# A change to a kernel

A Trainium2 kernel in raw Bass for eight cores. Each change is traced through the code before it is run; then its result is given, and at the end why.

## The reference

~~~python
import jax, jax.numpy as jnp
from jax import lax
D_MODEL = 1024
BATCH = 8
SEQ = 4096
DEPTH = 2
D_MIX = D_MODEL
D_A = D_MIX // 2
D_B = D_MIX - D_A
CHUNK = 128
H_A = 4
HD_A = D_A // H_A
H_B = 4
HD_B = D_B // H_B
CONV_W = 31
D_FF = 4 * D_MODEL
IN_COLS = 2 * D_A + 2 * D_B
EPS = 1e-6
def rms_norm(x, g):
    xf = x.astype(jnp.float32)
    y = xf * lax.rsqrt(jnp.mean(xf * xf, axis=-1, keepdims=True) + EPS)
    return (y * g.astype(jnp.float32)).astype(x.dtype)
def layer_norm(x, g, b):
    xf = x.astype(jnp.float32)
    mu = jnp.mean(xf, axis=-1, keepdims=True)
    var = jnp.mean(jnp.square(xf - mu), axis=-1, keepdims=True)
    y = (xf - mu) * lax.rsqrt(var + EPS)
    return (y * g.astype(jnp.float32) + b.astype(jnp.float32)).astype(x.dtype)
def spatial_gating(u_a, v_a, ln_g, ln_b, w_s, b_s):
    bsz, seq, _ = u_a.shape
    u = jax.nn.gelu(u_a, approximate=False)
    v = layer_norm(jax.nn.gelu(v_a, approximate=False), ln_g, ln_b)
    v = v.reshape(bsz, seq // CHUNK, CHUNK, H_A, HD_A)
    mask = jnp.tril(jnp.ones((CHUNK, CHUNK), dtype=w_s.dtype))
    w = w_s * mask[None]
    mixed = jnp.einsum('hts,bcshd->bcthd', w, v)
    mixed = mixed + jnp.transpose(b_s)[None, None, :, :, None]
    return u * mixed.reshape(bsz, seq, D_A)
def conformer_conv(val_b, gate_b, conv_w, conv_b, ln_g, ln_b):
    bsz, seq, _ = val_b.shape
    g = val_b * jax.nn.sigmoid(gate_b)
    c = lax.conv_general_dilated(
        g, conv_w[:, None, :].astype(g.dtype),
        window_strides=(1,), padding=[(CONV_W - 1, 0)],
        dimension_numbers=('NWC', 'WIO', 'NWC'),
        feature_group_count=D_B)
    c = c + conv_b
    c = layer_norm(c.reshape(bsz, seq, H_B, HD_B),
                   ln_g.reshape(H_B, HD_B), ln_b.reshape(H_B, HD_B))
    return jax.nn.silu(c).reshape(bsz, seq, D_B)
def setup_inputs(seed: int = 0) -> dict:
    key = jax.random.key(seed)
    ks = jax.random.split(key, 20)
    f32 = jnp.float32
    nrm = lambda k, shape, scale: jax.random.normal(k, shape, f32) * scale
    return {
        "x": jax.random.normal(ks[0], (BATCH, SEQ, D_MODEL), f32),
        "norm1_g": 1.0 + nrm(ks[1], (DEPTH, D_MODEL), 0.05),
        "w_in": nrm(ks[2], (DEPTH, D_MODEL, IN_COLS), D_MODEL ** -0.5),
        "sgu_ln_g": 1.0 + nrm(ks[3], (DEPTH, D_A), 0.05),
        "sgu_ln_b": nrm(ks[4], (DEPTH, D_A), 0.02),
        "sgu_w": nrm(ks[5], (DEPTH, H_A, CHUNK, CHUNK), CHUNK ** -0.5),
        "sgu_b": 1.0 + nrm(ks[6], (DEPTH, H_A, CHUNK), 0.1),
        "conv_w": nrm(ks[7], (DEPTH, CONV_W, D_B), CONV_W ** -0.5),
        "conv_b": nrm(ks[8], (DEPTH, D_B), 0.02),
        "conv_ln_g": 1.0 + nrm(ks[9], (DEPTH, D_B), 0.05),
        "conv_ln_b": nrm(ks[10], (DEPTH, D_B), 0.02),
        "w_out": nrm(ks[11], (DEPTH, D_MIX, D_MODEL), D_MIX ** -0.5),
        "norm2_g": 1.0 + nrm(ks[12], (DEPTH, D_MODEL), 0.05),
        "w_ff1": nrm(ks[13], (DEPTH, D_MODEL, D_FF), D_MODEL ** -0.5),
        "w_ff2": nrm(ks[14], (DEPTH, D_FF, D_MODEL), D_FF ** -0.5),
        "final_g": 1.0 + nrm(ks[15], (D_MODEL,), 0.05),
    }
def reference(x, norm1_g, w_in, sgu_ln_g, sgu_ln_b, sgu_w, sgu_b, conv_w, conv_b,
              conv_ln_g, conv_ln_b, w_out, norm2_g, w_ff1, w_ff2, final_g):
    for l in range(DEPTH):
        h = rms_norm(x, norm1_g[l])
        proj = jnp.einsum('bsd,dc->bsc', h, w_in[l])
        u_a = proj[..., :D_A]
        v_a = proj[..., D_A:2 * D_A]
        val_b = proj[..., 2 * D_A:2 * D_A + D_B]
        gate_b = proj[..., 2 * D_A + D_B:]
        a_out = spatial_gating(u_a, v_a, sgu_ln_g[l], sgu_ln_b[l], sgu_w[l], sgu_b[l])
        b_out = conformer_conv(val_b, gate_b, conv_w[l], conv_b[l],
                               conv_ln_g[l], conv_ln_b[l])
        mix = jnp.concatenate([a_out, b_out], axis=-1)
        x = x + jnp.einsum('bsc,cd->bsd', mix, w_out[l])
        h = rms_norm(x, norm2_g[l])
        f = jnp.square(jax.nn.relu(jnp.einsum('bsd,df->bsf', h, w_ff1[l])))
        x = x + jnp.einsum('bsf,fd->bsd', f, w_ff2[l])
    return rms_norm(x, final_g)
~~~

## The kernel

This version passes the check below. Parts that the changes do not touch are left out, as marked.

~~~python
import numpy as np
from contextlib import ExitStack
import concourse.bass as bass
import concourse.mybir as mybir
from concourse.bass_utils import run_bass_kernel_spmd
F32 = mybir.dt.float32
BF16 = mybir.dt.bfloat16
AF = mybir.ActivationFunctionType
ALU = mybir.AluOpType
AX = mybir.AxisListType
D = 1024
T = 4096
# ... lines 13 to 27 left out
LI = 2
# ... lines 29 to 56 left out
def following(na, nb):
    out = [[] for _ in range(na)]
    ia = ib = 0
    while ia < na or ib < nb:
        if ib >= nb or (ia < na and ia * nb <= ib * na):
# ... lines 62 to 83 left out
    def wait_ge(self, kind, *key):
        v = self.counts.known.get((kind,) + key)
        if v is None:
            assert not self.counts.known, (kind,) + key
            return
        if self.seen.get(kind, 0) < v:
            self.engine.wait_ge(self.counts.sem(kind), v)
            self.seen[kind] = v
def build_once(known):
# ... lines 93 to 104 left out
    wbd = nc.dram_tensor("wbd", [LI, NFILL, 128, 4096], BF16, kind="Internal").ap()
# ... lines 106 to 112 left out
    U = sb("U", [128, 4, TB], BF16)
# ... lines 114 to 150 left out
    PT = F_f32[:, 0:NPT]
    NJF = F_f32[:, NPT:NPT + 128]
    def gv(tc):
        return F_f32[:, tc * 512:(tc + 1) * 512]
    def cc_buf(gi):
        return (MIX_f32[:, 0:1024], MIX_f32[:, 1024:2048], SIGf, NSDf)[gi]
    def tsl(tt):
        return slice(tt * 512, (tt + 1) * 512)
    def chunks(ap):
        return ap.rearrange("p (c j m) -> p c j m", c=4, j=PH)
    def phases(ap):
        return ap.rearrange("p j (c m) -> p c j m", c=4)
    def mixv(kc, tt):
        return MIX[:, kc, :].rearrange("p (j m) -> p j m", j=PH)[:, :, tt * 128:(tt + 1) * 128]
    def pvc(off, i):
        return PV[:, off + i: off + i + 1]
    def xs(dc, tt):
        return X[:, dc, tsl(tt)]
    def ms(dc, tt):
        return MIX_f32[:, dc * 512:(dc + 1) * 512]
    def sqbuf(name, dc):
        return X2[:, dc, :] if name == "u" else VN[:, dc, :]
    def sqfirst(name):
        flat = (U if name == "u" else VN)[:].rearrange("p a b -> p (a b)")
        return flat[:, 0:1024].bitcast(F32)
    SQ_F32 = SQ[:].rearrange("p a b -> p (a b)").bitcast(F32)
# ... lines 177 to 183 stand in the diff
    def mean_ap(gi):
        return RT[:, gi // 2, (gi % 2) * NM:(gi % 2 + 1) * NM]
    relu_slots = [SIG[:, 0, :], SIG[:, 1, :], RT[:, 0, :], RT[:, 1, :]]
    NL = LI * NB
    def place(i):
        return i // LI, i % LI
    def is_last(i):
        return i % LI == LI - 1
    def has_more(i):
        return is_last(i) and i + 1 < NL
    def carry_of(i):
        if i == 0:
            return []
        if i % LI:
            return [("ss1", 1), ("h1", 8)]
        return [("fs", 1), ("fx", 10), ("xr", 8)]
    def expand(parts):
        return [(n, k) for n, c in parts for k in range(c)]
    def tensor_program():
        pe, on = nc.tensor, Waits(nc.tensor, C)
        emptied = {}
        turn = {"banks": [0, 1, 2, 3, 4, 5], "k": 0}
        def set_banks(banks):
            turn["banks"], turn["k"] = banks, 0
        def next_bank():
            b = turn["banks"][turn["k"] % len(turn["banks"])]
# ... lines 210 to 215 left out
        def weights_in(i, *fill):
            if i == 0 and fill[0] == "wi" and fill[1] >= 2:
                return
            if fill[0] == "tap":
                if i >= LI:
# ... lines 221 to 223 left out
        def norm_sum(i, n, tt, buf):
            b = 6 + tt
            claim(b, "ln", i, n, tt)
            first = NADD if added(i, n) else 0
            for dc in range(first, 8):
                if dc == first and first:
                    on.wait_ge("sqadd", i, n, tt, NADD)
                else:
                    on.wait_ge("sq", i, n, tt, dc)
                mm = pe.matmul(bank(b), lhsT=ONESB[:], rhs=sqbuf(buf, dc), start=(dc == first), stop=(dc == 7))
            mm.then_inc(*C.tick("ss", i, n, tt))
        def gated(i, tt, gi):
            sv, sg = slot_of(i, "wi", 2), slot_of(i, "wi", 3)
            weights_in(i, "wi", 2)
            weights_in(i, "wi", 3)
            bv = next_bank()
            claim(bv, "glu", i, tt, gi)
            for dc in range(8):
                on.wait_ge("h", i, "n1", tt, dc)
                pe.matmul(bank(bv), lhsT=W[:, sv, dc, gi * 128:(gi + 1) * 128], rhs=H[:, dc, tsl(tt)],
                          start=(dc == 0), stop=(dc == 7))
            bg = next_bank()
            claim(bg, "tanh", i, tt, gi)
            for dc in range(8):
                mm = pe.matmul(bank(bg), lhsT=W[:, sg, dc, gi * 128:(gi + 1) * 128], rhs=H[:, dc, tsl(tt)],
                               start=(dc == 0), stop=(dc == 7))
            mm.then_inc(*C.tick("proj", i, tt, gi))
# ... lines 251 to 264 stand in the diff
                    if dc == 7:
                        mm.then_inc(*C.tick("proj", 0, tt, gi))
        def v_mm(i, tc):
            s = slot_of(i, "wi", 1)
            weights_in(i, "wi", 1)
            b = V_BANK[tc]
            claim(b, "gv", i, tc)
            for dc in range(8):
                on.wait_ge("h", i, "n1", tc // 4, dc)
                mm = pe.matmul(bank(b), lhsT=H[:, dc, tc * 128:(tc + 1) * 128], rhs=W[:, s, dc, :],
                               start=(dc == 0), stop=(dc == 7))
            mm.then_inc(*C.tick("v", i, tc))
        def u_mm(i, cc, tt):
            s = slot_of(i, "wi", 0)
            weights_in(i, "wi", 0)
            b = U_BANK[cc][tt]
            claim(b, "ug", i, cc, tt)
            for dc in range(8):
                mm = pe.matmul(bank(b), lhsT=W[:, s, dc, cc * 128:(cc + 1) * 128], rhs=H[:, dc, tsl(tt)],
                               start=(dc == 0), stop=(dc == 7))
            mm.then_inc(*C.tick("u", i, cc, tt))
        def conv_mm(i, gi):
            l = i % LI
            tapf = tapflat(slot_of(i, "tap", gi))
            weights_in(i, "tap", gi)
            on.wait_ge("spread%d" % gi, i)
            on.wait_ge("halo", i)
            b0 = 4 + 2 * (gi % 2)
            for a in range(PH):
# ... lines 294 to 296 left out
                if i < LI:
                    on.wait_ge("taps", i, gi, a)
# ... lines 299 to 320 left out
        def sgu_mm(i, h, cg):
            l = i % LI
# ... lines 323 to 343 left out
        def wout_whole(i, tt, dco):
            b = next_bank()
            claim(b, "xo", i, tt, dco)
            wout_mm(i, tt, dco, b, range(8))
        def ff1_mm(i, q, tt, hc):
# ... lines 349 to 352 left out
            ff1_bank[(i, q, tt, hc)] = b
            for dc in range(8):
                on.wait_ge("h", i, "n2", tt, dc)
                mm = pe.matmul(bank(b), lhsT=W[:, s, dc, (hc % 4) * 128:(hc % 4 + 1) * 128], rhs=H[:, dc, tsl(tt)],
                               start=(dc == 0), stop=(dc == 7))
            mm.then_inc(*C.tick("ff1", i, q, tt, hc))
        def ff2_mm(i, q, tt, dco):
            s = slot_of(i, "w2", q, dco // 4)
            weights_in(i, "w2", q, dco // 4)
            b = next_bank()
            claim(b, "xf", i, q, tt, dco)
            ff2_bank[(i, q, tt, dco)] = b
            for hc in range(8):
                on.wait_ge("f", i, q, tt, hc)
                mm = pe.matmul(bank(b), lhsT=W[:, s, hc, (dco % 4) * 128:(dco % 4 + 1) * 128], rhs=Fb[:, tt, hc, :],
                               start=(hc == 0), stop=(hc == 7))
            mm.then_inc(*C.tick("ff2", i, q, tt, dco))
        on.wait_ge("sel")
        claim(0, "jones")
        pe.matmul(bank(0)[:, 0:128], lhsT=SEL[:], rhs=SEL[:], start=True, stop=True).then_inc(*C.tick("selmm"))
        on.wait_ge("ones")
        norm_sum(0, "n1", 0, "u")
        for i in range(NL):
            more, last = has_more(i), is_last(i)
            set_banks([0, 1, 2, 3, 4, 5])
            carry = expand(carry_of(i))
# ... lines 379 to 384 stand in the diff
                for k in fol[gi]:
                    if carry[k][0] == "ss1":
                        norm_sum(i, "n1", 1, "u")
                    if carry[k][0] == "fs":
                        norm_sum(i - 1, "nf", 1, "v")
            for gi in range(4):
                gated(i, 1, gi)
            if i == 0:
                on.wait_ge("cbs")
                on.wait_ge("njf")
                claim(2, "cbc")
                pe.matmul(bank(2)[:, 0:8], lhsT=NJF, rhs=CBS[:], start=True, stop=True).then_inc(*C.tick("cbm"))
                on.wait_ge("wm")
                for hf in range(2):
                    claim(6 + hf, "add")
                    pe.matmul(bank(6 + hf), lhsT=ONESB[:], rhs=WM[:, hf * 4:hf * 4 + 4, :].rearrange("p a t -> p (a t)"),
                              start=True, stop=True).then_inc(*C.tick("wsum", hf))
            if i < LI:
                on.wait_ge("jones")
            v_mm(i, 0)
            conv_mm(i, 0)
            v_mm(i, 1)
            conv_mean(i, 0)
            conv_mm(i, 1)
            v_mm(i, 2)
            conv_mean(i, 1)
            conv_mm(i, 2)
            v_mm(i, 3)
            conv_var(i, 0)
            conv_mean(i, 2)
            conv_mm(i, 3)
            v_mm(i, 4)
            v_mm(i, 5)
            conv_mean(i, 3)
            v_mm(i, 6)
            v_mm(i, 7)
            u_mm(i, 0, 0)
            u_mm(i, 1, 0)
            conv_var(i, 1)
            u_mm(i, 2, 0)
            u_mm(i, 3, 0)
            for h in range(4):
                sgu_mm(i, h, 0)
            for cc in range(4):
                u_mm(i, cc, 1)
            for dco in range(7):
                if dco == 2:
                    for h in range(4):
                        sgu_mm(i, h, 1)
                claim(OUT_BANK[dco], "xo", i, 0, dco)
                wout_mm(i, 0, dco, OUT_BANK[dco], range(6))
            for dco in range(7):
# ... lines 437 to 450 stand in the diff
                pre = expand([("sq", 8), ("ss", 1)]) if more and q == 2 else []
                fol = following(16, len(pre))
                for k in range(16):
                    ff2_mm(i, q, k // 8, k % 8)
                    for j in fol[k]:
                        if pre[j][0] == "ss":
                            norm_sum(i + 1, "n1", 0, "u")
            for hc in range(8):
                ff1_mm(i, 3, 0, hc)
            for dco in range(8):
                ff2_mm(i, 3, 0, dco)
            side = side_of(i)
            fol = following(8, len(side))
            for hc in range(8):
                ff1_mm(i, 3, 1, hc)
                for j in fol[hc]:
                    if side[j][0] == "fs":
                        norm_sum(i, "nf", 0, "v")
                    elif side[j][0] == "ss0":
                        norm_sum(i + 1, "n1", 0, "u")
                    elif side[j][0] == "ss1":
                        norm_sum(i + 1, "n1", 1, "u")
            for dco in range(8):
                ff2_mm(i, 3, 1, dco)
# ... lines 475 to 482 stand in the diff
        def square(i, n, tt, dc, src, buf):
            if src is ms:
                on.wait_ge("xm%d" % dc, i, tt)
            elif i == 0 and n == "n1":
                on.wait_ge("x%d%d" % (tt, dc), 0)
            elif n == "n2":
                on.wait_ge("xo", i, tt, dc)
            else:
                on.wait_ge("xf", i if n == "nf" else i - 1, 3, tt, dc)
            if dc == 0:
                if i == 0 and n == "n1":
                    pass
                elif buf == "v":
                    if n == "n2":
                        on.wait_ge("sgu", i, 3, 1)
                    else:
                        on.wait_ge("ss", i, "n2" if tt == 0 else "nf", 0)
                else:
                    if n == "n2":
                        on.wait_ge("sgu2", i, 3, 1)
                    else:
                        on.wait_ge("ss", *((i - 1, "n2", 1) if tt == 0 else (i, "n1", 0)))
            if added(i, n) and dc <= NADD:
                if dc in (1, 2) and prev["norm"]:
                    on.wait_ge("sqadd", *prev["norm"], dc + 2)
                elif dc >= 3:
                    on.wait_ge("sqadd", i, n, tt, dc - 2)
                if dc == NADD:
                    prev["norm"] = (i, n, tt)
                out = sqpart(buf, dc)
            else:
                out = sqbuf(buf, dc)
            act.activation(out=out, in_=src(dc, tt), func=AF.Square).then_inc(*C.tick("sq", i, n, tt, dc))
# ... lines 516 to 523 left out
        def rstd1(i, tt):
            rstd(i, "n1", tt, NSD[:, tt, :], ("h", i - 1, "n2", tt, 7) if i else None)
        def rstdf(i, tt):
            free = ("fin", i, 0, 7) if tt else (("fin", i - LI, 1, 7) if i >= LI else None)
# ... lines 528 to 547 left out
        def u_gelu(i, cc, tt):
            on.wait_ge("u", i, cc, tt)
            if cc == 0:
                on.wait_ge("ss", i, "n1", 1)
# ... lines 552 to 583 left out
        def silu(i, gi):
            l = i % LI
# ... lines 586 to 605 left out
        def n2_rstd(i, tt):
            rstd(i, "n2", tt, NSD[:, tt, :], ("silu", i, 3))
        for dc in range(8):
            square(0, "n1", 0, dc, xs, "u")
        rstd1(0, 0)
        for dc in range(8):
            square(0, "n1", 1, dc, xs, "v")
        for i in range(NL):
            more, last = has_more(i), is_last(i)
            carry = expand(carry_of(i))
            fol = following(4, len(carry))
            for gi in range(4):
# ... lines 618 to 620 left out
                for k in fol[gi]:
                    what, dc = carry[k]
                    if what == "ss1":
                        rstd1(i, 1)
                    elif what == "fs":
# ... lines 626 to 636 left out
            v_gelu(i, 3)
            conv_mean(i, 2)
            warm(AF.Ln)
            ln_conv(i, 0)
            ln_v(i, 0)
            conv_sq(i, 2)
            warm(AF.Silu)
            silu(i, 0)
            conv_mean(i, 3)
            silu(i, 1)
            v_gelu(i, 4)
            v_gelu(i, 5)
            conv_sq(i, 3)
            v_gelu(i, 6)
            v_gelu(i, 7)
            u_gelu(i, 0, 0)
            u_gelu(i, 1, 0)
            u_gelu(i, 2, 0)
            u_gelu(i, 3, 0)
            warm(AF.Ln)
            ln_conv(i, 1)
            ln_v(i, 1)
            warm(AF.Silu)
            silu(i, 2)
            silu(i, 3)
            for cc in range(4):
# ... lines 663 to 676 stand in the diff
                if more and q == 2:
                    for dc in range(8):
                        square(i + 1, "n1", 0, dc, ms, "u")
                    rstd(i + 1, "n1", 0, NSD[:, 0, :], ("h", i, "n2", 0, 7))
            for hc in range(8):
                relu(i, 3, 0, hc)
            for dco in range(8):
                if last:
                    square(i, "nf", 0, dco, xs, "v")
                else:
                    square(i + 1, "n1", 0, dco, xs, "u")
            side = side_of(i)
            fol = following(8, len(side))
            for hc in range(8):
                relu(i, 3, 1, hc)
                for j in fol[hc]:
                    what, dc = side[j]
                    if what == "fs":
                        rstdf(i, 0)
                    elif what == "sq1":
                        square(i + 1, "n1", 1, dc, ms, "u")
                    elif what == "ss0":
                        rstd1(i + 1, 0)
                    elif what == "ss1":
                        rstd1(i + 1, 1)
            for dco in range(8):
                if last:
                    square(i, "nf", 1, dco, xs, "v")
                else:
                    square(i + 1, "n1", 1, dco, xs, "u")
        rstdf(NL - 1, 1)
    def vector_program():
        dve, on = nc.vector, Waits(nc.vector, C)
        def norm_h(i, n, tt, dc, src):
            l = i % LI
            on.wait_ge("pv", 0)
            on.wait_ge("rstd", i, n, tt)
            if n == "n2":
                on.wait_ge("u", i, 3, tt)
            elif i > 0:
                on.wait_ge("ff1", i - 1, 3, tt, 7)
            if src is ms:
                on.wait_ge("xm%d" % dc, i, tt)
            ho, ns, xa = H[:, dc, tsl(tt)], NSD[:, tt, :], src(dc, tt)
# ... lines 721 to 726 stand in the diff
            out = sqbuf(buf, NADD) if k == NADD else sqfirst(buf)
            dve.tensor_tensor(out=out, in0=sqfirst(buf), in1=sqpart(buf, k),
                              op=ALU.add).then_inc(*C.tick("sqadd", i, n, tt, k))
        def final_x(i, tt, dc):
            on.wait_ge("rstd", i, "nf", tt)
            on.wait_ge("sq", i, "nf", tt, dc)
            on.wait_ge("xf", i, 3, tt, dc)
            dve.scalar_tensor_tensor(out=xs(dc, tt), in0=xs(dc, tt), scalar=pvc(O_GF, dc), in1=NSF[:], op0=ALU.mult,
                                     op1=ALU.mult).then_inc(*C.tick("fin", i, tt, dc))
        def final_step(i, tt, k):
            if k % 5 < 4:
                final_x(i, tt, (k // 5) * 4 + k % 5)
        def gate(i, tt, gi):
            on.wait_ge("tanh", i, tt, gi)
            if i and not is_last(i):
                on.wait_ge("h", i, "n1", 1, 7)
            if i and is_last(i):
                on.wait_ge("wout", i - 1, 1, 7)
            dve.tensor_tensor(out=phases(mixv(4 + gi, tt)), in0=chunks(SIG[:, gi % 2, :]),
                              in1=chunks(bank(proj_banks.get((i, tt, gi), (0, 0))[0])), op=ALU.mult).then_inc(*C.tick("glu", i, tt, gi))
        def taps(i, k):
            l, gi, a = i % LI, k // 5, k % 5 - 1
            if a < 0:
                lg = l * 16 + gi * 4
                on.wait_ge("mask")
                on.wait_ge("tapcast")
                dve.tensor_tensor(out=TP8[:, lg:lg + 4, :].rearrange("p g (c s) -> p g c s", c=32),
                                  in0=TAPS[:, lg:lg + 4, 32:36].unsqueeze(2).to_broadcast([128, 4, 32, 4]),
                                  in1=MASK[:].unsqueeze(1).unsqueeze(3).to_broadcast([128, 4, 32, 4]),
                                  op=ALU.mult).then_inc(*C.tick("tap8", i, gi))
                return
            before = slot_before(i, "tap", gi)
            if before is not None:
                on.wait_ge(*before)
                n = i * NFILL + FILL_NO[("tap", gi)] - SLOTS
                on.wait_ge("ws%d" % slot_of(i, "tap", gi), n)
            lg = l * 4 + gi
            out = tapflat(slot_of(i, "tap", gi))[:, a * 1024:(a + 1) * 1024].rearrange("p (q c s) -> p q c s", c=32, s=PH)
            dve.tensor_tensor(out=out, in0=TAPS[:, lg * 4 + a, 0:32].rearrange("p (q s) -> p q s", s=PH).unsqueeze(2)
                              .to_broadcast([128, 8, 32, PH]),
                              in1=MASK[:].unsqueeze(1).unsqueeze(3).to_broadcast([128, 8, 32, PH]),
                              op=ALU.mult).then_inc(*C.tick("taps", i, gi, a))
# ... lines 769 to 791 left out
        def conv_red(i, gi):
            l, b0 = i % LI, 4 + 2 * (gi % 2)
# ... lines 794 to 801 left out
        def conv_evac(i, gi):
            l, b0 = i % LI, 4 + 2 * (gi % 2)
# ... lines 804 to 806 left out
            elif gi == 0:
                on.wait_ge("wout", i - 1, 1, 7)
                if not is_last(i):
                    on.wait_ge("h", i, "n1", 1, 7)
            if gi == 2:
                on.wait_ge("glu", i, 1, 3)
            if gi == 3:
                on.wait_ge("h", i, "n1", 1, 7)
# ... lines 815 to 834 left out
        def v_norm(i, tc):
            on.wait_ge("vrstd", i, tc // 4)
            if i == 0:
                on.wait_ge("ss", 0, "n1", 1)
            elif is_last(i - 1):
                on.wait_ge("ss", i - 1, "nf", 1)
            else:
                on.wait_ge("ss", i - 1, "n2", 0)
            dve.tensor_scalar(out=VN[:, tc, :], in0=gv(tc), scalar1=MV[:, tc, 0:1], scalar2=RV[:, tc:tc + 1],
                              op0=ALU.subtract, op1=ALU.mult).then_inc(*C.tick("vn", i, tc))
        def sgu(i, h, cg):
            l = i % LI
# ... lines 847 to 864 left out
        def wout_add(i, tt, dco):
            on.wait_ge("wout", i, tt, dco)
            if i % LI == 0:
                on.wait_ge("x%d%d" % (tt, dco), i)
            else:
                on.wait_ge("sq", i, "n1", tt, dco)
            dve.tensor_tensor(out=chunks(xs(dco, tt)), in1=chunks(xs(dco, tt)),
                              in0=bank(wout_bank.get((i, tt, dco), 0)).rearrange("p (j c m) -> p c j m", j=PH, c=4),
                              op=ALU.add).then_inc(*C.tick("xo", i, tt, dco))
# ... lines 874 to 881 left out
        def ff2_add(i, q, tt, dco):
            on.wait_ge("ff2", i, q, tt, dco)
            if q == 0:
                on.wait_ge("sq", i, "n2", tt, dco)
                on.wait_ge("h", i, "n2", tt, dco)
            else:
                on.wait_ge("xf", i, q - 1, tt, dco)
            dve.tensor_tensor(out=xs(dco, tt), in0=bank(ff2_bank.get((i, q, tt, dco), 0)), in1=xs(dco, tt),
# ... lines 890 to 895 left out
        for dc in range(8):
            norm_h(0, "n1", 0, dc, xs)
        cast_taps()
        for k in range(10):
            taps(0, k)
        for i in range(NL):
            nb, l = place(i)
            more, last = has_more(i), is_last(i)
            on.wait_ge("tailzero")
            for gi in range(4):
                if i > 0:
                    on.wait_ge("conv", i - 1, gi)
                    on.wait_ge("gout%d" % gi, i - 1)
                if i >= LI:
                    on.wait_ge("tail", i - LI, gi)
            dve.tensor_copy(out=GP[:, :, :, 0:HALO], in_=TAIL[:, l]).then_inc(*C.tick("halo", i))
            carry = expand(carry_of(i))
            fol = following(4, len(carry))
            for gi in range(4):
                gate(i, 0, gi)
                if i == 0 and gi == 3:
                    for dc in range(8):
                        norm_h(0, "n1", 1, dc, xs)
                for k in fol[gi]:
                    what, dc = carry[k]
                    if what == "h1":
# ... lines 922 to 928 stand in the diff
                if stage[k] >= 0:
                    gate(i, 1, stage[k])
                for j in fol[k]:
# ... lines 932 to 942 stand in the diff
            v_stat(i, 2)
            conv_red(i, 2)
            v_stat(i, 3)
            conv_evac(i, 2)
            conv_norm(i, 0)
            conv_norm(i, 1)
            conv_red(i, 3)
            for tc in range(4):
                v_norm(i, tc)
            conv_evac(i, 3)
            for tc in range(4, 8):
                v_stat(i, tc)
            sgu(i, 0, 0)
            sgu(i, 1, 0)
            conv_norm(i, 2)
            conv_norm(i, 3)
            sgu(i, 2, 0)
            sgu(i, 3, 0)
            for tc in range(4, 8):
                v_norm(i, tc)
            for h in range(4):
                sgu(i, h, 1)
            for dco in range(8):
# ... lines 966 to 981 stand in the diff
                    ff1_mul(i, q, 0, hc)
                    if q == 0:
                        for k in fol[hc]:
                            if k:
                                norm_h(i, "n2", 1, k - 1, xs)
                for hc in range(8):
                    ff1_mul(i, q, 1, hc)
                for k in range(16):
                    ff2_add(i, q, k // 8, k % 8)
                    if more and q == 2 and 2 <= k <= 2 * NADD and k % 2 == 0:
                        sq_add(i + 1, "n1", 0, k // 2, "u")
            for hc in range(8):
                ff1_mul(i, 3, 0, hc)
            for dco in range(8):
                ff2_add(i, 3, 0, dco)
                if more:
                    norm_h(i + 1, "n1", 0, dco, ms)
                if 2 <= dco <= NADD + 1:
                    if last:
                        sq_add(i, "nf", 0, dco - 1, "v")
                    else:
                        sq_add(i + 1, "n1", 0, dco - 1, "u")
            side = side_of(i)
            fol = following(8, len(side))
            for hc in range(8):
                ff1_mul(i, 3, 1, hc)
                for j in fol[hc]:
                    what, k = side[j]
                    if what == "fx":
                        final_step(i, 0, k)
                    elif what == "h0":
                        norm_h(i + 1, "n1", 0, k, xs)
                    elif what == "sq1" and 1 <= k <= NADD:
                        sq_add(i + 1, "n1", 1, k, "u")
            for dco in range(8):
                ff2_add(i, 3, 1, dco)
                if more:
                    norm_h(i + 1, "n1", 1, dco, ms)
                if 2 <= dco <= NADD + 1:
                    if last:
                        sq_add(i, "nf", 1, dco - 1, "v")
                    else:
                        sq_add(i + 1, "n1", 1, dco - 1, "u")
        for k in range(10):
            final_step(NL - 1, 1, k)
    def pool_program():
        gp, on = nc.gpsimd, Waits(nc.gpsimd, C)
# ... lines 1029 to 1034 left out
        def masks():
            gp.memset(MASK[:], 1.0).then_inc(*C.tick("mz", 0))
            on.wait_ge("mz", 0)
            gp.affine_select(out=MASK[:], in_=MASK[:], pattern=[[-PH, 32]], compare_op=ALU.is_ge, fill=0.0, base=0,
                             channel_multiplier=1).then_inc(*C.tick("mz", 1))
            on.wait_ge("mz", 1)
            gp.affine_select(out=MASK[:], in_=MASK[:], pattern=[[PH, 32]], compare_op=ALU.is_ge, fill=0.0, base=PH - 1,
                             channel_multiplier=-1).then_inc(*C.tick("mask"))
            gp.memset(TAIL[:], 0.0).then_inc(*C.tick("tailzero"))
        def consts():
            on.wait_ge("pt", 0)
            on.wait_ge("mask")
            on.wait_ge("tailzero")
            for j in range(PH):
                rows = slice(32 * j, 32 * j + 32)
                if j:
                    on.wait_ge("wmq", j - 1)
                w = gp.affine_select(out=WM[rows].rearrange("p a (j m) -> p a j m", j=PH),
                                     in_=PT[rows, T_WS:T_WS + 1024].rearrange("p (a j m) -> p a j m", a=8, j=PH),
                                     pattern=[[0, 8], [1, PH], [PH, 32]], compare_op=ALU.is_ge, fill=0.0, base=-j,
                                     channel_multiplier=-PH)
                w.then_inc(*(C.tick("wmq", j) if j < PH - 1 else C.tick("wm")))
        gp.memset(SEL[:], 0.0).then_inc(*C.tick("sz"))
        on.wait_ge("sz")
        gp.affine_select(out=SEL[:].rearrange("p (c j) -> p c j", j=PH), in_=SEL[:].rearrange("p (c j) -> p c j", j=PH),
                         pattern=[[0, 32], [1, PH]], compare_op=ALU.not_equal, fill=1.0, base=0,
                         channel_multiplier=-1).then_inc(*C.tick("sel"))
        for i in range(NL):
            l = i % LI
            for fill in FILLS:
                if fill[0] == "tap":
                    continue
# ... lines 1067 to 1076 stand in the diff
                before = slot_before(i, *fill)
                if before is not None:
                    on.wait_ge(*before)
                if fill == ("wo", 0):
                    on.wait_ge("spread3", i)
                elif fill == ("w1", 0, 1):
                    on.wait_ge("gather3", i)
                n = i * NFILL + FILL_NO[fill] - SLOTS
                if 0 <= n < LI * NFILL and FILLS[n % NFILL][0] != "tap":
                    on.wait_ge("ws%d" % s, n)
                if i >= LI:
                    on.wait_ge("ws%d" % slot_of(l, *fill), l * NFILL + FILL_NO[fill])
                    gp.dma_start(out=tapflat(s), in_=wbd[l, FILL_NO[fill]]).then_inc(*C.dma("w%d" % s, i, fill))
                    continue
                gp.dma_start(out=W[:, s, :, :], in_=src).then_inc(*C.dma("w%d" % s, i, fill))
                if i == 0 and fill == ("wi", 0):
                    consts()
    def sync_program():
        sp, on = nc.sync, Waits(nc.sync, C)
        def x_load(i, tt, dc):
            nb = i // LI
            if i > 0:
                on.wait_ge("out%d%d" % (tt, dc // 4), i - 1)
            t0 = nb * TB + tt * 512
            sp.dma_start(out=xs(dc, tt), in_=xT[dc * 128:(dc + 1) * 128, t0:t0 + 512]).then_inc(*C.dma("x%d%d" % (tt, dc), i))
        def x_ahead(i, tt, dc):
            nb = i // LI
            t0 = nb * TB + tt * 512
            if tt == 0:
                on.wait_ge("wout", i - 1, 1, 7)
            else:
                on.wait_ge("h", i, "n1", 0, dc)
# ... lines 1109 to 1113 left out
        def spread_in(i, gi):
            on.wait_ge("sout%d" % gi, i)
            if i > 0:
                on.wait_ge("gout%d" % gi, i - 1)
                on.wait_ge("conv", i - 1, gi)
            sp.dma_start(out=GP[:, gi, :, HALO:HALO + NM],
                         in_=spd[gi].rearrange("a p m -> p a m")).then_inc(*C.dma("spread%d" % gi, i))
# ... lines 1121 to 1136 left out
        def out_store(i, tt, hf):
            nb = i // LI
            c0 = nb * TB + tt * 512
            on.wait_ge("fin", i, tt, hf * 4 + 3)
            dst = outT.rearrange("(dc p) t -> p dc t", p=128)[:, hf * 4:hf * 4 + 4, c0:c0 + 512]
            sp.dma_start(out=dst, in_=X[:, hf * 4:hf * 4 + 4, tsl(tt)]).then_inc(*C.dma("out%d%d" % (tt, hf), i))
        sp.dma_start(out=PV[:], in_=pv_d).then_inc(*C.dma("pv", 0))
        for dc in range(8):
            x_load(0, 0, dc)
        sp.dma_start(out=PT[:, T_TAP:], in_=pt_d[:, T_TAP:]).then_inc(*C.dma("ptap", 0))
        on.wait_ge("wk4", 0)
        for dc in range(8):
            x_load(0, 1, dc)
        sp.dma_start(out=PT[:, 0:T_TAP], in_=pt_d[:, 0:T_TAP]).then_inc(*C.dma("pt", 0))
        for i in range(NL):
            more = has_more(i)
            if i >= LI:
                for gi in range(4):
                    on.wait_ge(*slot_before(i, "tap", gi))
                    on.wait_ge("tapst%d" % gi, i % LI)
                    s = slot_of(i, "tap", gi)
                    sp.dma_start(out=tapflat(s), in_=tapd[(i % LI) * 4 + gi]).then_inc(*C.dma("tapld%d" % gi, i))
            if i >= LI and i % LI == 0:
                for hf in range(2):
                    out_store(i - 1, 1, hf)
                for dc in range(8):
                    x_load(i, 0, dc)
            for gi in range(4):
# ... lines 1165 to 1175 stand in the diff
            if i < LI:
                for cg in (2, 3, 1, 0):
                    keep(i, "wi", cg)
            gather_out(i, 0)
            gather_out(i, 1)
            gather_in(i, 0)
            gather_in(i, 1)
            gather_out(i, 2)
            gather_out(i, 3)
            gather_in(i, 2)
            gather_in(i, 3)
            if i < LI:
                keep(i, "wo", 0)
                keep(i, "wo", 1)
                for q in range(4):
                    for k in range(2):
                        keep(i, "w1", q, k)
                    for k in range(2):
                        keep(i, "w2", q, k)
                    if q == 0 and more:
                        for dc in range(8):
                            x_ahead(i + 1, 0, dc)
            if more:
                if i >= LI:
                    for dc in range(8):
                        x_ahead(i + 1, 0, dc)
                for dc in range(8):
# ... lines 1203 to 1255 left out
def kernel(**inputs):
# ... lines 1257 to 1267 left out
    res = run_bass_kernel_spmd(nc, in_maps, core_ids=list(range(B)))
# ... lines 1269 to 1273 left out
~~~

## The check

Each version is built for the chip and then run in the instruction-level simulator with its race detector on. The run must end, and the outputs must be finite and agree with the reference within bounds. A version can fail by a data race, a semaphore race, a deadlock, NaN or inf, wrong values, a read of memory that it has not written, or a refusal by the build. The simulator fills memory that was never written with NaN and refuses most reads of bytes that still belong to an earlier tile. The race detector takes semaphore waits and drains, with what follows from them, as order. Queue order serves between TensorE's matmuls and transposes, except in the row-tile case below; on another engine it does not order a compute instruction's write after an earlier compute instruction's read, whatever the distance. It also counts as data races, when nothing orders them, two engines on one PSUM bank and 32-partition quadrant, reads included; two matmuls from different row tiles of one tiling mode into one bank and quadrant; and two Pool instructions in which different Q7 cores both read or both write the same 16 partitions, the cores being counted from each operand's start partition. A wait on an engine's compute instruction covers its earlier compute instructions. Most reads of SBUF or PSUM bytes last written under another tensor's name are refused, padding included.

## Change 1, to the kernel above

~~~diff
--- before.py
+++ after.py
@@ -177,7 +177,7 @@
     def sqpart(name, dc):
         return sqfirst(name) if dc == 0 else SQ_F32[:, (dc % 2) * 512:(dc % 2) * 512 + 512]
     def added(i, n):
-        return i > 0 or n != "n1"
+        return n != "n1" or i % LI > 0
     NADD = 4
     def tapflat(slot):
         return W[:, slot, :, :].rearrange("p a b -> p (a b)")
@@ -251,14 +251,14 @@
             proj_banks[(i, tt, gi)] = (bv, bg)
         def gated_first(tt):
             sv, sg = slot_of(0, "wi", 2), slot_of(0, "wi", 3)
-            for gi in range(4):
+            for gi in range(3):
                 proj_banks[(0, tt, gi)] = (2 * gi, 2 * gi + 1)
                 claim(2 * gi, "glu", 0, tt, gi)
                 claim(2 * gi + 1, "tanh", 0, tt, gi)
             for dc in range(8):
                 on.wait_ge("wk%d" % dc, 0)
                 on.wait_ge("h", 0, "n1", tt, dc)
-                for gi in range(4):
+                for gi in range(3):
                     for b, s in ((2 * gi, sv), (2 * gi + 1, sg)):
                         mm = pe.matmul(bank(b), lhsT=W[:, s, dc, gi * 128:(gi + 1) * 128], rhs=H[:, dc, tsl(tt)],
                                        start=(dc == 0), stop=(dc == 7))
@@ -379,6 +379,7 @@
             fol = following(4, len(carry))
             if i == 0:
                 gated_first(0)
+                gated(0, 0, 3)
                 norm_sum(0, "n1", 1, "v")
             for gi in range(4 if i else 0):
                 gated(i, 0, gi)
@@ -437,14 +438,14 @@
                 wout_mm(i, 0, dco, OUT_BANK[dco], range(6, 8))
             set_banks([5, 4, 0, 2, 1, 3])
             wout_whole(i, 0, 7)
-            wout_whole(i, 1, 0)
-            norm_sum(i, "n2", 0, "v")
-            for dco in range(1, 8):
+            for dco in range(8):
                 wout_whole(i, 1, dco)
+                if dco == 1:
+                    norm_sum(i, "n2", 0, "v")
             for q in range(3):
                 for hc in range(8):
                     ff1_mm(i, q, 0, hc)
-                    if q == 0 and hc == 0:
+                    if q == 0 and hc == 1:
                         norm_sum(i, "n2", 1, "u")
                 for hc in range(8):
                     ff1_mm(i, q, 1, hc)
@@ -475,8 +476,8 @@
         norm_sum(NL - 1, "nf", 1, "v")
     def side_of(i):
         if not is_last(i):
-            return expand([("ss0", 1), ("h0", 8)])
-        return expand([("fs", 1), ("fx", 10)] + ([("sq1", 8), ("ss1", 1)] if has_more(i) else []))
+            return expand([("none", 1), ("ss0", 1), ("h0", 8)])
+        return expand([("none", 1), ("fs", 1), ("fx", 10)] + ([("sq1", 8), ("ss1", 1)] if has_more(i) else []))
     def scalar_program():
         act, on = nc.scalar, Waits(nc.scalar, C)
         prev = {"norm": None}
@@ -663,14 +664,14 @@
                 u_gelu(i, cc, 1)
             for dco in range(8):
                 square(i, "n2", 0, dco, xs, "v")
-            square(i, "n2", 1, 0, xs, "u")
-            n2_rstd(i, 0)
-            for dco in range(1, 8):
+            for dco in range(8):
                 square(i, "n2", 1, dco, xs, "u")
+                if dco == 1:
+                    n2_rstd(i, 0)
             for q in range(3):
                 for hc in range(8):
                     relu(i, q, 0, hc)
-                    if q == 0 and hc == 0:
+                    if q == 0 and hc == 1:
                         n2_rstd(i, 1)
                 for hc in range(8):
                     relu(i, q, 1, hc)
@@ -721,6 +722,8 @@
             dve.scalar_tensor_tensor(out=ho, in0=xa, scalar=pvc(O_G1 if n == "n1" else O_G2, l * 8 + dc), in1=ns,
                                      op0=ALU.mult, op1=ALU.mult).then_inc(*C.tick("h", i, n, tt, dc))
         def sq_add(i, n, tt, k, buf):
+            if not added(i, n):
+                return
             on.wait_ge("sq", i, n, tt, k)
             if k > 1:
                 on.wait_ge("sqadd", i, n, tt, k - 1)
@@ -922,7 +925,10 @@
                         norm_h(i, "n1", 1, dc, xs)
                     elif what == "fx":
                         final_step(i - 1, 1, dc)
-            extra = list(range(20 if i else 0)) if nb == 0 else []
+            if nb == 0 and i:
+                for k in range(5):
+                    taps(i, k)
+            extra = (list(range(5, 15)) if i else list(range(10, 15))) if nb == 0 else []
             fol = following(11, len(extra))
             stage = [0, -1, 1, -1, -1, 2, -1, -1, 3, -1, -1]
             for k in range(11):
@@ -932,11 +938,12 @@
                     taps(i, extra[j])
             if i == 0:
                 late_consts()
-                for k in range(10, 20):
-                    taps(0, k)
             conv_red(i, 0)
             v_stat(i, 0)
             conv_evac(i, 0)
+            if nb == 0:
+                for k in range(15, 20):
+                    taps(i, k)
             v_stat(i, 1)
             conv_red(i, 1)
             conv_evac(i, 1)
@@ -966,16 +973,13 @@
                 wout_add(i, 0, dco)
                 if 2 <= dco <= NADD + 1:
                     sq_add(i, "n2", 0, dco - 1, "v")
-            wout_add(i, 1, 0)
-            for dco in range(1, 6):
+            for dco in range(8):
                 wout_add(i, 1, dco)
-                if dco >= 2:
+                if 2 <= dco <= NADD + 1:
                     sq_add(i, "n2", 1, dco - 1, "u")
-                if dco >= 2:
-                    norm_h(i, "n2", 0, 2 * dco - 4, xs)
-                    norm_h(i, "n2", 0, 2 * dco - 3, xs)
-            wout_add(i, 1, 6)
-            wout_add(i, 1, 7)
+                if 3 <= dco <= 6:
+                    norm_h(i, "n2", 0, 2 * dco - 6, xs)
+                    norm_h(i, "n2", 0, 2 * dco - 5, xs)
             for q in range(3):
                 fol = following(8, 9)
                 for hc in range(8):
@@ -1067,10 +1071,11 @@
                 s = slot_of(i, *fill)
                 src = src_of[fill[0]](l, fill).rearrange("(kc p) c -> p kc c", p=128)
                 if i == 0 and fill == ("wi", 2):
+                    masks()
+                    on.wait_ge("x06", 0)
                     for kc in range(8):
                         gp.dma_start(out=W[:, s:s + 2, kc, :],
                                      in_=w_in[kc * 128:(kc + 1) * 128, 1024:2048].rearrange("p (a c) -> p a c", a=2)).then_inc(*C.dma("wk%d" % kc, 0))
-                    masks()
                     on.wait_ge("x17", 0)
                 if i == 0 and fill[0] == "wi" and fill[1] >= 2:
                     continue
@@ -1165,11 +1170,12 @@
                 spread_out(i, gi)
                 if gi:
                     spread_in(i, gi - 1)
+            spread_in(i, 3)
+            for gi in range(4):
                 if i < LI:
                     on.wait_ge("taps", i, gi, PH - 1)
                     sp.dma_start(out=tapd[(i % LI) * 4 + gi],
                                  in_=tapflat(slot_of(i, "tap", gi))).then_inc(*C.dma("tapst%d" % gi, i))
-            spread_in(i, 3)
             if i >= LI and i % LI == 0:
                 for dc in range(8):
                     x_load(i, 1, dc)
~~~

### Trace

**Step 1. The hunks.**
1. `added` is now false for n1 at i = 2, 4, 6 (LI = 2); U/X2, SQ and the sqadd semaphore.
2. `gated_first` covers gi 0..2, banks 0..5.
3. `gated(0, 0, 3)` follows it; bank rotation shifts.
4. PE: n2 sums move to after dco 1 and hc 1.
5. `side_of` gains a leading "none".
6. ACT: `n2_rstd` moves likewise.
7. `sq_add` returns when not added.
8. DVE: taps at nb = 0 are split into three places.
9. DVE: n2 norm_h moves one dco later.
10. Pool: `masks()` comes first, with a wait on x06 ahead of the wk DMAs.
11. Sync: `spread_in(i, 3)` precedes the four tap stores.

**Step 2. Do all parties agree on `added`?** For i = 2, n1: `square` takes `out = sqbuf(buf, dc)` for all eight dc; `norm_sum` has first = 0 and waits `"sq"` at each dc; `sq_add` returns before its wait or tick. No remaining wait names a sqadd of (2, "n1", ..): `prev["norm"]` is set only inside the added branch, and `norm_sum` waits sqadd only if first is nonzero. The next added norm waits on the last added one's k = 3 and 4, the last users of its two SQ halves. Counts agree.

**Step 3. Are X2[:, 0..3] free when i = 2 squares into them?** X2's declaration is left out; by size it may share bytes with U. The first square waits `on.wait_ge("ss", *((i - 1, "n2", 1) ...` , that is, the sum over U/X2 of n2 tt 1. That sum waited sqadd 4, whose increment covers DVE's earlier adds on `sqfirst`; n2 tt 1 itself began after `sgu2`. For tt = 1 the wait is ss(2, n1, 0), whose increment is on the last of the eight reads. Afterwards `u_gelu` waits ss(i, n1, 1). Every old reader is behind a semaphore.

The source `ms` is refilled by `x_ahead` for tt 1 after h(i, n1, 0, dc). That norm_h waits rstd, which needs ss, which needs all eight squares. Dropping the adds removes no order there.

**Step 4. Banks at i = 0.** `set_banks([0..5])` starts at 0 and `gated_first` does not advance it. `gated(0,0,3)` therefore gets 0 and 1, last claimed for glu(0,0,0) and tanh(0,0,0). The body of `claim` is partly unseen, but its arguments name the event that empties the bank. `gated` returns early on weights; PE has already waited wk0 to wk7 and h 0..7 in `gated_first`. proj_banks for gi 3 is stored by the line `proj_banks[(i, tt, gi)] = (bv, bg)`, so DVE reads bank 0.

Could that stall? gated(0,0,3) needs DVE's gate(0,0,0), which needs tanh(0,0,0), which needs proj(0,0,0), already ticked. Next, tt 1: gi 0 gets 2,3; gi 1 gets 4,5; gi 2 gets 0,1; gi 3 gets 2,3 again, needing glu(0,1,0). DVE issues that at stage k = 0. ACT's place for rstd1(0,1) is in lines 618 to 620, not shown; the DVE counterpart is after gate 3, which fits the new PE order.

**Step 5. Bank 2 and `cbc`.** Bank 2 was last claimed by glu(0,1,1); now by glu(0,1,3). So cbm waits for DVE stage k = 8. Does DVE need cbm before then? `late_consts()` stands after the 11-trip loop. Inside the loop are gates and taps(0, 10..14). Those wait mask, tapcast and possibly `slot_before`. tapcast comes from `cast_taps()` earlier on DVE. `slot_before` is unseen; for taps 0..9 it must be met before any gate, and the four wi plus four tap fills are the first eight, so a None is likely for gi 2 but unproved. A dependency on gated(0,1,3) would also be met, since that needs only stage 0.

Banks 6 and 7: norm_sum tt 1 claims 7, and `wsum` claims both after the `ln` events. No conflict.

**Step 6. Taps at 15..19.** They are placed after `conv_evac(i, 0)`. conv_red(i, 0) needs conv_mm(i, 0): taps of gi 0, spread0, halo. For i = 0 those taps precede the loop; for i = 1 the added `taps(i, k)` for k 0..4 does. conv_mm(i, 3) waits `"taps", i, 3, a`, and PE reaches it after conv_mm 2, which needs gi 0's banks released; the release is before or at conv_evac. `extra` is 5..14 at i = 1, so 0..19 are each made once. taps reads TAPS and MASK, not the F region that gv overwrites.

**Step 7. Sync.** The stores wait `"taps", i, gi, PH - 1`; the gi 3 one comes after conv_evac(i, 0). All four spread_in are already issued, so conv_mm can run: no cycle. Does any overwrite of a tap slot lose its order with the store's read? Pool waits ws only for fills that are not taps, while `slot_before` is unseen. The wo fills wait spread3, and spread3 no longer follows the stores in the queue. The DMA page of the Trainium skill says queue order does not order completion. The `keep` and gather DMAs still follow the stores. This hunk removes no printed wait on `tapst`, leaving a residual risk only.

**Step 8. The n2 block.** ACT: squares (1,0) and (1,1), then n2_rstd(0). Square (1,1) waits sqadd(n2,0,3), issued in DVE's first loop at dco 4. DVE: dco 0 and 1 give xo 0 and 1; dco 2 adds k = 1, needing sq(1,1), issued before the rstd. At dco 3, k = 2 needs sq(1,2), after the rstd, which needs ss(n2,0), which PE issues after wout_whole(1,1); then norm_h 0, 1. dco 6 gives norm_h 6, 7: all eight, and sq_add k = 1..4. Square (1,3) needs sqadd 1 and (1,4) needs sqadd 2, both earlier on DVE. No cycle.

**Step 9. hc 1.** `following(8, 9)` gives fol[0] = [0, 1], so norm_h(n2, 1, 0) follows ff1_mul of hc 0. It waits an rstd after relu hc 1. PE's ff1 for hc 0 and hc 1 takes banks 2 and 1, emptied by xo(1,2) and xo(1,3); both precede on DVE. relu has four slots, so hc 1 should not wait on ff1_mul of hc 1; its body is unseen. Closed on the printed slots.

**Step 10. `side_of`.** For length 10, fol[0] = [none, ss0]; for 21, [none, fs, fx0]; for 12, [none, fs]. All three programs share the list and ignore "none"; k is counted within each name, so h0 is still 0..7.

**Step 11. Pool.** x06 is loaded by sync with no wait in front, and sync's wait for wk4 comes later: no cycle. The next x06 load, at i = 2, follows work that needed the wk weights, hence follows this wait. masks keeps its mz waits between Pool instructions.

**Step 12. Weighing.** No printed fault is found. The riskiest new access is the write of X2[:, 0..3] at even i, closed by the wait on ss(i - 1, "n2", 1). The residue is the unseen `slot_before` and relu slot order, where a deadlock would be the most likely failure. The forecast is a pass.

Verdict before the run: it passes the check (chance of passing: 84 in 100).

### Result

The version passed the check. It also gave the right result on a Trainium2 chip.

## Why change 1 passed

A near version produced NaN or inf:

~~~text
NonfiniteError: U has 142 nan elements, 0.2166748046875%
~~~

From that version to this one:

~~~diff
--- before.py
+++ after.py
@@ -723,4 +723,6 @@
                                      op0=ALU.mult, op1=ALU.mult).then_inc(*C.tick("h", i, n, tt, dc))
         def sq_add(i, n, tt, k, buf):
+            if not added(i, n):
+                return
             on.wait_ge("sq", i, n, tt, k)
             if k > 1:
~~~

The easiest place to break is `added`, which three printed routines, `square`, `norm_sum` and `sq_add`, must obey alike. For n1 at i = 2, 4, 6 it is now false, so `square` writes eight bf16 squares with `out = sqbuf(buf, dc)`, and `norm_sum` starts at dc 0 and waits only for `"sq"`. The calls for these norms, such as `sq_add(i + 1, "n1", 0, k // 2, "u")` under `if more and q == 2`, still stand in `vector_program`; `if not added(i, n): return` makes them do nothing.

Without it, `sq_add` for k = 1 to 3 adds the SQ scratch, no longer written for this norm, into `sqfirst`, a float32 view over the first 1024 bf16 elements of U: the squares of dc 0 and 1. The matmul then reads float32 sums as bf16. The low half of each sum has arbitrary bits, and about 1 in 256 such patterns has an all-ones exponent.

The message fits: 142 at 0.2166748046875% means 65536 elements, which is 128 x 512, one dc block. Half are low halves, so about 128 bad values are expected. That X2 overlays U is likely (its declaration is left out). On this path `norm_sum` does not wait for `"sqadd"` either. The deciding rule is from the code: writer, adder and reader of one buffer must agree on its format. Before the change `added` was true there, so by design squares 0 to 4 were float32, their total went to block 4 as bf16, and `norm_sum` skipped blocks 0 to 3.

The trace in hindsight. The forecast was right. Step 2 decided it: `sq_add` "returns before its wait or tick", beside `square` and `norm_sum` on the unadded path. It did not say what the adds would have done to the squares. Step 12 called the write of X2[:, 0..3] the riskiest; the near version broke in those bytes, through a different instruction.

Step 4 rested on the unseen body of `claim`, step 5 on `slot_before`, step 6 on where conv banks are released, step 7 on left-out `slot_before` lines, step 9 on the unseen relu body and ff1 bank choice. The pass settles these doubts for the simulator, and the right chip result agrees for the run made.

To carry over. When a predicate that selects a data path is narrowed, check every routine that belongs to the old path, including calls in another engine's program that never tested the predicate, and ask what format the shared bytes then hold.
